# A change to a kernel

A Trainium2 kernel in raw Bass. Each change is traced through the code before it is run; then its result is given, and at the end why.

## The inputs

From the reference program:

~~~python
D_MODEL = 1024
BATCH = 1
SEQ = 256
DEPTH = 2
N_A = DEPTH // 2
PLE_DIM = 256
NORM_EPS = 1e-6
L2_EPS = 1e-6
GDN_QK_HEADS = 8
GDN_V_HEADS = 16
GDN_HEAD_DIM = 128
GDN_CONV = 4
GDN_CHUNK = 64
GDN_QK_W = GDN_QK_HEADS * GDN_HEAD_DIM
GDN_V_W = GDN_V_HEADS * GDN_HEAD_DIM
GDN_CONV_W = 2 * GDN_QK_W + GDN_V_W
GDN_IN_W = GDN_CONV_W + GDN_V_W + 2 * GDN_V_HEADS
NSA_HEADS = 16
NSA_GROUPS = 4
NSA_HEAD_DIM = 64
NSA_REP = NSA_HEADS // NSA_GROUPS
CMP_BLOCK = 32
CMP_STRIDE = 16
CMP_HIDDEN = 256
SEL_BLOCK = 64
SEL_TOPK = 16
WINDOW = 512
Q_BLOCK = 128
FORCED_SCORE = 1e4
NSA_Q_W = NSA_HEADS * NSA_HEAD_DIM
NSA_QG_W = NSA_Q_W + 3 * NSA_HEADS
NSA_KV_W = 6 * NSA_GROUPS * NSA_HEAD_DIM
FFN_HIDDEN = ((8 * D_MODEL + 3 * 256 - 1) // (3 * 256)) * 256
kernel_name = "yoco_gdn_nsa_hybrid"
_drawn_inputs = setup_inputs
def setup_inputs(seed: int = 0) -> dict:
    key = jax.random.key(seed)
    ks = jax.random.split(key, 24)
    f32 = jnp.float32
    n_b = DEPTH - N_A
    def nrm(k, shape, fan_in):
        return jax.random.normal(k, shape, f32) * (fan_in ** -0.5)
    def gain(k, shape):
        return 1.0 + 0.05 * jax.random.normal(k, shape, f32)
    dt = jnp.exp(jax.random.uniform(ks[10], (N_A, GDN_V_HEADS), f32, math.log(1e-3), math.log(1e-1)))
    return {
        "x": jax.random.normal(ks[0], (BATCH, SEQ, D_MODEL), f32),
        "p": jax.random.normal(ks[1], (DEPTH, BATCH, SEQ, PLE_DIM), f32),
        "mix_pre_norm": gain(ks[2], (DEPTH, D_MODEL)),
        "mix_post_norm": gain(ks[3], (DEPTH, D_MODEL)),
        "ffn_pre_norm": gain(ks[4], (DEPTH, D_MODEL)),
        "ffn_post_norm": gain(ks[5], (DEPTH, D_MODEL)),
        "gdn_w_in": nrm(ks[6], (N_A, D_MODEL, GDN_IN_W), D_MODEL),
        "gdn_conv_w": nrm(ks[7], (N_A, GDN_CONV, GDN_CONV_W), GDN_CONV),
        "gdn_a_log": jnp.log(jax.random.uniform(ks[8], (N_A, GDN_V_HEADS), f32, 1.0, 16.0)),
        "gdn_dt_bias": dt + jnp.log(-jnp.expm1(-dt)),
        "gdn_o_norm": gain(ks[9], (N_A, GDN_HEAD_DIM)),
        "gdn_w_out": nrm(ks[11], (N_A, GDN_V_W, D_MODEL), GDN_V_W),
        "kv_norm": gain(ks[12], (D_MODEL,)),
        "kv_w": nrm(ks[13], (D_MODEL, NSA_KV_W), D_MODEL),
        "cmp_pos": 0.1 * jax.random.normal(ks[14], (2, CMP_BLOCK, NSA_HEAD_DIM), f32),
        "cmp_w1": nrm(ks[15], (2, CMP_BLOCK * NSA_HEAD_DIM, CMP_HIDDEN), CMP_BLOCK * NSA_HEAD_DIM),
        "cmp_w2": nrm(ks[16], (2, CMP_HIDDEN, NSA_HEAD_DIM), CMP_HIDDEN),
        "nsa_w_qg": nrm(ks[17], (n_b, D_MODEL, NSA_QG_W), D_MODEL),
        "nsa_w_o": nrm(ks[18], (n_b, NSA_Q_W, D_MODEL), NSA_Q_W),
        "ffn_w_in": nrm(ks[19], (DEPTH, D_MODEL, 2 * FFN_HIDDEN), D_MODEL),
        "ffn_w_out": nrm(ks[20], (DEPTH, FFN_HIDDEN, D_MODEL), FFN_HIDDEN),
        "ple_w_in": nrm(ks[21], (DEPTH, PLE_DIM, D_MODEL), PLE_DIM),
        "ple_w_gate": nrm(ks[22], (DEPTH, D_MODEL, D_MODEL), D_MODEL),
    }
def setup_inputs(seed=0):
    import zlib
    import numpy as np
    out = dict(_drawn_inputs(seed))
    spreads = {}
    factors = {}
    for name, (base, spread) in spreads.items():
        noise = np.random.default_rng([zlib.crc32(name.encode()), seed]).standard_normal(out[name].shape)
        drawn = base * np.exp(spread * noise) if base else spread * noise
        out[name] = __import__('jax').numpy.asarray(drawn.astype(out[name].dtype))
    for name, factor in factors.items():
        out[name] = (out[name] * factor).astype(out[name].dtype)
    return out
~~~

## The kernel

This version passes the check below. Parts that the changes do not touch are left out, as marked.

~~~python
from contextlib import ExitStack
import concourse.bass as bass
from concourse import mybir
P = 128
T = 256
TT = T // P
DM = 1024
KD = DM // P
HK, HV, HD = 8, 16, 128
CONVW = (2 * HK + HV) * HD
FFN = 2816
KF = FFN // P
# ... lines 13 to 16 left out
UW = 256
# ... lines 18 to 29 left out
STAGES = [("qkv", 8), ("z", 4), ("gout", 4), ("fin0", 11), ("fout0", 6), ("pin0", 1), ("gate0", 2),
          ("kv", 3), ("q", 2), ("wo", 2), ("fin1", 11), ("fout1", 6), ("pin1", 1), ("gate1", 2)]
PAIRS = {s[0]: s[1] for s in STAGES}
U0 = {}
_u = 0
for _n, _p in STAGES:
    U0[_n] = _u
# ... lines 37 to 41 left out
RING_OFF = 160
FLIPPED = ("gate0", "kv", "q", "wo", "fin1", "fout1", "pin1")
def place(stage, q):
    if stage.startswith("pin"):
        return 1 if stage in FLIPPED else 0
    return 1 - q if stage in FLIPPED else q
# ... lines 48 to 53 left out
def build(nc, x, p, mix_pre_norm, mix_post_norm, ffn_pre_norm, ffn_post_norm, gdn_w_in, gdn_conv_w, gdn_a_log,
          gdn_dt_bias, gdn_o_norm, gdn_w_out, kv_norm, kv_w, cmp_pos, cmp_w1, cmp_w2, nsa_w_qg, nsa_w_o,
          ffn_w_in, ffn_w_out, ple_w_in, ple_w_gate, out):
    with ExitStack() as ctx:
# ... lines 58 to 61 left out
        raw = sb("w_raw", [P, 2, 8 * UW])
        whi = sb("w_hi", [P, 2, 8 * UW], F32R)
        wlo = sb("w_lo", [P, 2, 8 * UW], F32R)
# ... lines 65 to 189 left out
            names = "abcd"[:len(shape)]
            return v.rearrange(f"p ({' '.join(names)}) -> p {' '.join(names)}", **dict(zip(names, shape))) \
                if len(shape) > 1 else v
        def over(ap, axis, n):
            shape = list(ap.shape)
            shape.insert(axis, n)
            return ap.unsqueeze(axis).to_broadcast(shape)
        def gain(col, k):
            return vecs[:, col + k:col + k + 1]
        MIXPRE, MIXPOST, FFNPRE, FFNPOST, KVN, ONORM, POS = (0, 8), (16, 24), (32, 40), (48, 56), 64, 72, 96
        landed = [sem("landed0"), sem("landed1")]
        ring = landed + [sem(f"ring{i}") for i in range(2, RING)]
        S = {}
        for name in ("wt_act wt_dve hi_done lo_done hi_first lo_first unit_done x_in x_in1 w_first vec0_in vec_in small_in gain_in "
                     "cst_pool cst_dve mixg_ps mixg_sb xn_act xn_dve xt_ps h_ready "
                     "h_sq sq_ready root_done rpost_done xhi_done xlo_done vec_ps vec_sb pre_root rcol_done rb_ps rpre_done "
                     "res_ps res_sb ss_b fin_ps tr_ps ht_ps g_ps ple_m kv_ps v_sb kv_sb q_sb tk_ps tk_sb ba_ps ba_dve ba_act "
                     "tap_done conv_dve conv_extra conv_done silu_done l2_sq sum_ps sum_sb sumt_ps l2_dve l2_root cum_ps cum_act cum_dve "
                     "gtri_done kq_ps dA_ps dA_ex dQ_ps dQ_ex eq_ps eq_ex a_sb qk_sb qdec_sb kt_ps ktok_sb vt_ps bv_sb w_init "
                     "y_ps y_sb t_ps t_sb ap_sb wp_sb zq_hi zq_lo hi_half wq_hi mk_dve p0_act mx0_dve z_ps w_upd u_ps vn_sb fv_sb s_ps s_sb ks_ps r1_sb o_ps o_sb o_sq on_dve on_root on_rec ot_sb "
                     "ot_ps ohi_done olo_done zs_sb "
                     "sg_done hid_done fhi_done flo_done pt_ps phi_done plo_done sgm_done "
                     "ablk_act ablk_dve pts_act w1_in hid_ps hb_sb hid_sb kc_ps kc_sb "
                     "gt_ps gt_dve gt_done cs_ps cs_dve cs_act pct_ps pct_sb fx_dve "
                     "sc_ps mx_dve p_act rl_dve pw_dve ptr_ps av_ps ahi alo out_st").split():
            S[name] = sem(name)
        def block_copies(copy, v, done):
            for par in range(2):
                for e in range(2):
                    src = ckv[64 * e:64 * e + 64, v].rearrange("p t (n c r) -> p c t n r", c=8, r=2)[:, :, :, :, par]
                    dst = ablk[64 * par:64 * par + 64, v, :, 0:60].rearrange("p c (t e n) -> p c t e n", t=2, e=2)
                    for half in range(2):
                        for t in range(2):
                            last = copy(dst[:, 8 * half:8 * half + 8, t, e, :], src[:, :, t, half:half + NC], *cargs(v))
                        last.then_inc(done, 1)
# ... lines 225 to 230 stand in the diff
            return ap.rearrange("p h (m e b) -> p h m e b", e=2, b=b)[:, :, :, 0, :]
        def o_low(head):
            j, n = divmod(head, 4)
            return 2 * j + n if n < 2 else HK + 2 * j + n - 2
        def ring_raw(u):
            s = u % RING
            return raw[:, s, :] if s < 2 else gdn[:, 2048 * (s - 2):2048 * (s - 1)]
        def ring_count(u):
            return 32 * (u // RING) + (16 if u % RING == 0 else 32)
        block = ctx.enter_context(nc.Block())
        win = gdn_w_in[0].rearrange("(k p) n -> p k n", p=P)
        wout = gdn_w_out[0].rearrange("(k p) n -> p k n", p=P)
        fin = [ffn_w_in[i].rearrange("(k p) (s n) -> p k s n", p=P, s=2) for i in range(2)]
        fout = [ffn_w_out[i].rearrange("(k p) n -> p k n", p=P) for i in range(2)]
        pin = [ple_w_in[i].rearrange("(k p) n -> p k n", p=P) for i in range(2)]
        pgt = [ple_w_gate[i].rearrange("(k p) n -> p k n", p=P) for i in range(2)]
        wkv = kv_w.rearrange("(k p) n -> p k n", p=P)
        wvv = kv_w.rearrange("(k p) (s n) -> p k s n", p=P, s=3)
        wqg = nsa_w_qg[0].rearrange("(k p) n -> p k n", p=P)
        wwo = nsa_w_o[0].rearrange("(k p) n -> p k n", p=P)
        def source(stage, i, q):
            cols = bass.ds(i * (2 * UW) + q * UW, UW)
            if stage == "qkv":
                return win[:, :, cols]
            return wqg[:, :, cols]
        def wide_source(stage, u):
            if stage == "z":
                return win[:, 4 * (u % 2):4 * (u % 2) + 4, CONVW + (u // 2) * NW:CONVW + (u // 2 + 1) * NW]
            if stage == "gout":
                return wout[:, 4 * (u % 4):4 * (u % 4) + 4, (u // 4) * NW:(u // 4 + 1) * NW]
            if stage[:4] == "fout":
                k = sum(FOUT_K[:u % 6])
                return fout[int(stage[4])][:, k:k + FOUT_K[u % 6], (u // 6) * NW:(u // 6 + 1) * NW]
            w = wwo if stage == "wo" else pgt[int(stage[4])]
            return w[:, 4 * (u % 2):4 * (u % 2) + 4, (u // 2) * NW:(u // 2 + 1) * NW]
# ... lines 266 to 268 left out
        def _(sp):
            def halves(q, dst, src, n):
                for e in range(2):
                    part = slice(0, n // 2) if e == 0 else slice(n // 2, n)
                    sp.dma_start(dst[:, part, :], src[:, part, :]).then_inc(landed[q], 16)
            def pairs(q, src):
                dst = raw[:, q, :].rearrange("p (k s n) -> p k s n", s=2, n=UW)
                for e in range(2):
                    sp.dma_start(dst[:, :, e, :], src[:, :, e, :]).then_inc(landed[q], 16)
            def load(stage, i, q):
                halves(q, raw[:, q, :].rearrange("p (k n) -> p k n", n=UW), source(stage, i, q), KD)
            def load_wide(stage, u):
                n = unit_width(stage, u)
                if stage.startswith("pin"):
                    halves(u, raw[:, u, 0:n].rearrange("p (k n) -> p k n", n=NW),
                           pin[int(stage[3])][:, u, :].rearrange("p (c n) -> p c n", n=NW), 2)
                    return
                halves(u % 2, raw[:, u % 2, 0:n].rearrange("p (k n) -> p k n", n=NW), wide_source(stage, u), n // NW)
            def load_fin(layer, i, q):
                pairs(q, fin[layer][:, 4 * q:4 * q + 4, :, bass.ds(i * UW, UW)])
            def load_kv(u):
# ... lines 290 to 292 left out
                halves(u % 2, raw[:, u % 2, :].rearrange("p (k n) -> p k n", n=UW), kv_source(u), KD)
            sp.dma_start(h[:, 0, :], x[0, 0:P, :]).then_inc(S["x_in"], 16)
            sp.dma_start(h[:, 1, :], x[0, P:T, :]).then_inc(S["x_in1"], 16)
            first = raw[:, 0, :].rearrange("p (k n) -> p k n", n=UW)
            sp.dma_start(first[:, 0:4, :], source("qkv", 0, 0)[:, 0:4, :]).then_inc(S["w_first"], 16)
            sp.dma_start(first[:, 4:8, :], source("qkv", 0, 0)[:, 4:8, :]).then_inc(landed[0], 16)
            for u in range(1, 2 * PAIRS["qkv"]):
                if u >= RING:
                    sp.wait_ge(S["lo_done"], u - RING + 1)
                dst, src = ring_raw(u).rearrange("p (k n) -> p k n", n=UW), source("qkv", u // 2, u % 2)
                for part in (slice(0, 4), slice(4, 8)):
                    sp.dma_start(dst[:, part, :], src[:, part, :]).then_inc(ring[u % RING], 16)
            def stream(stage):
                for u in range(2 * PAIRS[stage]):
                    sp.wait_ge(S["lo_done"], U0[stage] + u - 1)
                    load_wide(stage, u)
            def ffn_weights(layer):
                with sp.Fori(0, PAIRS["fin0"]) as i:
                    for q in range(2):
                        sp.wait_ge(S["lo_done"], i * 2 + (U0[f"fin{layer}"] + q - 1))
# ... lines 313 to 318 left out
            for u in range(6):
                sp.wait_ge(S["lo_done"], U0["kv"] + u - 1)
                load_kv(u)
            for i in range(PAIRS["q"]):
                for q in range(2):
                    sp.wait_ge(S["lo_done"], U0["q"] + 2 * i + q - 1)
                    load("q", i, q)
            stream("wo")
# ... lines 327 to 334 left out
        def _(pool):
            g = nc.gpsimd
            def small_transfers():
                pool.wait_ge(landed[0], 16)
                pool.wait_ge(landed[1], 32)
# ... lines 340 to 347 left out
                for i in range(2):
                    pool.dma_start(ptok[:, i], p[i, 0].rearrange("(a p) d -> p a d", p=P)).then_inc(S["small_in"], 16)
                for n, row in ((0, mix_post_norm[0]), (1, ffn_post_norm[0])):
                    pool.dma_start(pgain[:, n, :], row.partition_broadcast(P)).then_inc(S["gain_in"], 16)
            n = [0]
            def sel(dst, src, op, fill, base, pattern, cm):
                if n[0]:
                    pool.wait_ge(S["cst_pool"], n[0])
                g.affine_select(out=dst, in_=src, compare_op=op, fill=fill, base=base, pattern=pattern,
                                channel_multiplier=cm).then_inc(S["cst_pool"], 1)
                n[0] += 1
            pool.wait_ge(S["cst_dve"], 2)
            sel(ident[:, :], ident[:, :], ALU.not_equal, 1.0, 0, [[-1, P]], 1)
            pool.wait_ge(S["cst_dve"], N_DCST)
            sel(tri_le[:, :], ones[:, :], ALU.is_ge, 0.0, 0, [[1, P]], -1)
            sel(tri_gt[:, :], ones[:, :], ALU.is_gt, 0.0, 0, [[-1, P]], 1)
            sel(identb[:, :], ident[:, :], ALU.is_ge, 0.0, 0, [[0, P]], 0)
            sel(causb[:, :], causb[:, :], ALU.is_ge, NEG, 0, [[-1, P]], 1)
            sel(cmask[:, :, :], cmask[:, :, :], ALU.is_ge, NEG, -31, [[P, TT], [-16, NC]], 1)
            for v in range(1, LV):
                b = 1 << v
                m = masks[:, v, :].rearrange("p (m b) -> p m b", b=b)
                sel(m, m, ALU.is_ge, 0.0, 0, [[-b, P // b], [0, b]], 1)
                sel(m, m, ALU.is_ge, 0.0, b - 1, [[b, P // b], [0, b]], -1)
            for base in (0, -P):
                sel(even0[:, :], even0[:, :], ALU.not_equal, 1.0, base, [[-1, P]], 2)
            sel(rmask[:, :], rmask[:, :], ALU.is_ge, 0.0, 0, [[-NC, NR]], 1)
            sel(rmask[:, :], rmask[:, :], ALU.is_ge, 0.0, NC - 1, [[NC, NR]], -1)
            assert n[0] == N_CST
            small_transfers()
            w1 = cmp_w1.rearrange("v (c p) n -> p v c n", p=P)
            for part in range(8):
                pool.wait_ge(S["unit_done"], U0["fin0"] + 2 * part + 2)
                pool.dma_start(pw1[:, part // 4, 4 * (part % 4):4 * (part % 4) + 4, :],
                               w1[:, part // 4, 4 * (part % 4):4 * (part % 4) + 4, :]).then_inc(S["w1_in"], 16)
# ... lines 383 to 388 stand in the diff
            def transpose(o, i):
                return nc.tensor.transpose(o, i, ident[:, :])
            def unit_products(q, b, xh, xl, tile, k, start, stop):
                o, col = bank(b, 2, T)[:, tile, :], k * UW + tile * P
                mm(o, whi[:, q, col:col + P], xh(k), start=start, stop=False, skip_group_check=True)
                mm(o, whi[:, q, col:col + P], xl(k), start=False, stop=False, skip_group_check=True)
                return mm(o, wlo[:, q, col:col + P], xh(k), start=False, stop=stop, skip_group_check=True)
            def stage_unit(name, q, xh, xl, i, b):
                pe.wait_ge(S["lo_done"], i * 2 + (U0[name] + q + 1))
                for tile in range(2):
                    for k in range(KD):
                        last = unit_products(place(name, q), b, xh, xl, tile, k, k == 0, k == KD - 1)
                last.then_inc(S["unit_done"], 1)
            def token_products(q, n, b, xs, a, kk, k0, first, end):
                hi, lo = xs(k0 + kk, a)
                o, w_h, w_l = bank(b, NW), whi[:, q, kk * NW:(kk + 1) * NW], wlo[:, q, kk * NW:(kk + 1) * NW]
                mm(o, hi, w_h, start=first and kk == 0, stop=False, skip_group_check=True)
                mm(o, hi, w_l, start=False, stop=False, skip_group_check=True)
                return mm(o, lo, w_h, start=False, stop=end and kk == n - 1, skip_group_check=True)
            def unit_by_k(q, n, banks, xs, k0, first, end, ready=None):
                for kk in range(n):
                    if ready:
                        ready(k0 + kk)
                    for a in range(TT):
                        last = token_products(q, n, banks[a], xs, a, kk, k0, first, end)
                last.then_inc(S["unit_done"], 1)
            def unit_by_token(q, n, banks, xs, k0, first, end, first_done=None, ready=None, between=None):
                for a in range(TT):
                    for kk in range(n):
                        if ready:
                            ready(k0 + kk, a)
                        last = token_products(q, n, banks[a], xs, a, kk, k0, first, end)
                    if a == 0:
                        if first_done:
                            last.then_inc(S[first_done], 1)
                        if between:
                            between()
                last.then_inc(S["unit_done"], 1)
# ... lines 427 to 434 left out
            def token(a):
                return slice(a * P, (a + 1) * P)
# ... lines 437 to 450 left out
            def post_stage(name, ks, banks, xs, ready=None, after_first=None):
                per = len(ks)
                for c in range(2):
                    for u in range(per):
                        pe.wait_ge(S["lo_done"], U0[name] + c * per + u + 1)
                        k0 = sum(ks[:u])
                        if u < per - 1:
                            unit_by_k(place(name, u % 2), ks[u], banks[c], xs, k0, u == 0, False, ready if c == 0 else None)
                        else:
                            unit_by_token(place(name, u % 2), ks[u], banks[c], xs, k0, u == 0, True, "res_ps",
# ... lines 461 to 463 left out
            def logit_rows(c0, n, b, hi_k, lo_k):
                o, cols = ps[0:n, b, 0:T], slice(c0, c0 + n)
# ... lines 466 to 500 left out
            for k in range(KD):
# ... lines 502 to 504 left out
                if k == 4:
                    pe.wait_ge(S["lo_done"], 1)
                for tile in range(2):
                    last = unit_products(0, QKV_BANKS[0], x_hi, x_lo, tile, k, k == 0 and tile == 0, k == KD - 1)
            last.then_inc(S["unit_done"], 1)
# ... lines 510 to 541 left out
            def delta(j):
# ... lines 543 to 569 left out
                def y_products(v, c):
# ... lines 571 to 577 left out
                    for n in range(2):
                        pair = slice(2 * n, 2 * n + 2)
# ... lines 580 to 603 left out
                def z_part(part):
                    q, kk = divmod(part, 4)
                    if kk < 3:
                        pe.wait_ge(S["zq_lo"], 3 * (2 * j + q) + kk + 1)
                    else:
                        pe.wait_ge(S["lo_done"], U0["z"] + 2 * j + q + 1)
# ... lines 610 to 613 left out
                    if kk == 3:
                        last.then_inc(S["unit_done"], 1)
# ... lines 616 to 697 left out
            def ffn_and_ple(layer):
# ... lines 699 to 710 left out
                def block_(i, par, before=None):
                    banks = (2 * par, 2 * par + 1)
                    pe.wait_ge(S["lo_done"], i * 2 + (U0[fin_] + 1))
                    unit_by_k(place(fin_, 0), 4, banks, x_tok, 0, True, False)
                    if before:
                        before()
                    pe.wait_ge(S["lo_done"], i * 2 + (U0[fin_] + 2))
                    unit_by_token(place(fin_, 1), 4, banks, x_tok, 4, False, True, "fin_ps")
# ... lines 719 to 723 left out
                pe.wait_ge(S["lo_done"], U0[fin_] + 1)
                unit_by_token(place(fin_, 0), 4, (0, 1), x_tok, 0, True, False, None, first_operand)
                pe.wait_ge(S["lo_done"], U0[fin_] + 2)
                unit_by_token(place(fin_, 1), 4, (0, 1), x_tok, 4, False, True, "fin_ps",
# ... lines 728 to 746 left out
                for u in range(2):
                    pe.wait_ge(S["lo_done"], U0[pin_] + u + 1)
                    for c in range(2):
                        for a in range(TT):
                            o, s, col = bank(4 + 2 * c + a, NW), place(pin_, u), u * DM + c * NW
                            mm(o, phl[:, u, token(a)], whi[:, s, col:col + NW], start=u == 0, stop=False, skip_group_check=True)
                            mm(o, phl[:, u, token(a)], wlo[:, s, col:col + NW], start=False, stop=False, skip_group_check=True)
                            last = mm(o, phl[:, 2 + u, token(a)], whi[:, s, col:col + NW], start=False, stop=u == 1,
                                      skip_group_check=True)
                    last.then_inc(S["unit_done"], 1)
                    turned_rows(u, hb + 4, gate_spot)
                g0 = x0 + 16
                for c in range(2):
                    for u in range(2):
                        pe.wait_ge(S["lo_done"], U0[gate_] + 2 * c + u + 1)
                        if u == 0:
                            pe.wait_ge(S["xlo_done"], g0 + (2, 4)[c])
                        unit_by_token(place(gate_, u), 4, ((2, 3), (0, 1))[c], x_tok, 4 * u, u == 0, u == 1, "g_ps" if u else None,
# ... lines 765 to 774 left out
            pe.wait_ge(S["lo_done"], U0["kv"] + 1)
            unit_by_token(place("kv", 0), 4, (2, 3), big_tok8, 0, True, False, None,
                          lambda k, a: pe.wait_ge(S["xlo_done"], 28 + k + 1), lambda: shared_turned(1))
            pe.wait_ge(S["lo_done"], U0["kv"] + 2)
            unit_by_token(place("kv", 1), 4, (2, 3), big_tok8, 4, False, True, "kv_ps",
# ... lines 780 to 825 left out
            halves = (slice(0, 64), slice(64, 128))
# ... lines 827 to 911 left out
            post_stage("wo", (4, 4), ((4, 5), (2, 3)), big_tok8, lambda k: pe.wait_ge(S["alo"], k + 1),
# ... lines 913 to 915 left out
        def _(act):
# ... lines 917 to 921 left out
            def split(stage, q, i=0):
                u = i * 2 + (U0[stage] + q)
# ... lines 924 to 926 left out
                else:
                    act.wait_ge(landed[q], i * 32 + (16 * U0[stage] + 16 + 16 * q - RING_OFF))
                if stage.startswith("pin"):
                    act.wait_ge(S["unit_done"], U0[stage] - 1)
                elif stage.startswith("gate") and q == 0 and isinstance(i, int) and i == 0:
                    act.wait_ge(S["unit_done"], U0[stage] - 2)
                elif not isinstance(u, int) or u >= 2:
                    act.wait_ge(S["unit_done"], u - 1)
                c0 = DM * q if stage.startswith("pin") else 0
                A(whi[:, place(stage, q), c0:c0 + n], ring_raw(u) if stage == "qkv" else raw[:, q, 0:n],
                  ACT.Copy).then_inc(S["hi_done"], 1)
            def split_halves(stage, q):
                act.wait_ge(landed[q], 16 * U0[stage] + 16 + 16 * q - RING_OFF)
                act.wait_ge(S["unit_done"], U0[stage] + q - 1)
                for part, done in ((slice(0, 2 * NW), "hi_half"), (slice(2 * NW, 4 * NW), "hi_done")):
                    A(whi[:, place(stage, q), part], raw[:, q, part], ACT.Copy).then_inc(S[done], 1)
# ... lines 943 to 958 left out
            def x_item(n, dst, src, scale=None):
                if n >= 2:
                    act.wait_ge(S["xlo_done"], n - 1)
                if scale is None:
                    A(dst, src, ACT.Copy).then_inc(S["xhi_done"], 1)
                else:
                    A(dst, src, ACT.Copy, scale=scale).then_inc(S["xhi_done"], 1)
# ... lines 966 to 970 left out
            def squares_of_y(n, name, banks, c, a):
                if a == 0:
                    act.wait_ge(S["res_ps"], 2 * n + c + 1)
                else:
                    act.wait_ge(S["unit_done"], U0[name] + PAIRS[name] * (c + 1))
# ... lines 976 to 1004 left out
            A(xn[:, 0, :], h[:, 0, :], ACT.Copy, scale=rcol[:, 0:1]).then_inc(S["xn_act"], 1)
            act.wait_ge(S["mixg_sb"], 1)
            for k in range(KD):
                act.wait_ge(S["xt_ps"], k + 1)
                A(xhi[:, k, :], bank((k + 1) % 8, T), ACT.Copy, scale=mixg[:, k:k + 1]).then_inc(S["xhi_done"], 1)
                if k == 1:
                    act.wait_ge(S["w_first"], 16)
                    A(whi[:, 0, 0:4 * UW], raw[:, 0, 0:4 * UW], ACT.Copy).then_inc(S["hi_first"], 1)
                if k == 3:
                    act.wait_ge(landed[0], 16)
                    A(whi[:, 0, 4 * UW:], raw[:, 0, 4 * UW:], ACT.Copy).then_inc(S["hi_done"], 1)
            split("qkv", 1)
            table(ACT.Silu)
            def taps(u):
                act.wait_ge(S["unit_done"], u + 1)
# ... lines 1020 to 1023 left out
                for n in range(2):
                    A(acc[:, u % 4, n, :], bank(QKV_BANKS[u % 4], 2, T)[:, n, :], ACT.Copy,
# ... lines 1026 to 1032 left out
            for u in range(14):
# ... lines 1034 to 1037 left out
                if u == 3:
                    act.wait_ge(S["small_in"], 16 * 9)
                    A(wtok[:, 0, :, 0:2 * HV], wba, ACT.Copy).then_inc(S["wt_act"], 1)
                    A(wtok[:, 0, :, 2 * HV:], wgt, ACT.Copy).then_inc(S["wt_act"], 1)
# ... lines 1042 to 1047 left out
            def quarter(u, part):
                q = u % 2
                if part == 0:
                    act.wait_ge(landed[q], 16 * (u - q) + 16 + 16 * q - RING_OFF)
                    act.wait_ge(S["unit_done"], u - 1)
                c4 = slice(part * 512, (part + 1) * 512)
                A(whi[:, q, c4], raw[:, q, c4], ACT.Copy).then_inc(S["hi_done" if part == 3 else "zq_hi"], 1)
            def z_quarter(m):
                if m < 32:
                    quarter(U0["z"] + m // 4, m % 4)
# ... lines 1058 to 1064 left out
            def delta(j):
                def turned(v, c):
                    act.wait_ge(S["t_ps"], 12 * j + 2 * (v - 1) + c + 1)
                    A(TTp[:, c], bank((5, 1)[c], 2, P), ACT.Copy).then_inc(S["t_sb"], 1)
                def w_packed(v, c):
                    act.wait_ge(S["w_upd"], 14 * j + 2 * (v - 1) + c + 1)
                    act.wait_ge(S["w_init"], 2 * j + c + 1)
                    A(Wp[:, c].rearrange("p n (h i) -> p (n h) i", i=64).rearrange("p h (m b) -> p h m b", b=1 << v),
                      even(W[:, c], 1 << v), ACT.Copy).then_inc(S["wp_sb"], 1)
                def a_packed(v):
# ... lines 1075 to 1078 left out
                    A(Ap[:, v % 2].rearrange("p h (m b) -> p h m b", b=1 << v),
                      even(dA.rearrange("p c h i -> p (c h) i"), 1 << v), ACT.Copy).then_inc(S["ap_sb"], 1)
                if j:
                    act.wait_ge(S["u_ps"], 2 * j)
                for c in range(2):
                    A(even(W[:, c], 1), even(over(ident[:, :], 1, 4), 1), ACT.Copy).then_inc(S["w_init"], 1)
# ... lines 1085 to 1091 left out
                A(ktok, bank(5, 2, 2, P), ACT.Copy).then_inc(S["ktok_sb"], 1)
# ... lines 1093 to 1109 left out
                A(Ss, bank(2, 4, P), ACT.Copy).then_inc(S["s_sb"], 1)
# ... lines 1111 to 1115 left out
                act.wait_ge(S["unit_done"], U0["z"] + 2 * j + 2)
# ... lines 1117 to 1128 left out
                else:
                    for part in range(4):
                        quarter(U0["gout"], part)
# ... lines 1132 to 1136 left out
            def o_out(c, j):
# ... lines 1138 to 1140 left out
                A(osb[:, c], bank((1, 3)[c], 4, P), ACT.Copy).then_inc(S["o_sb"], 1)
# ... lines 1142 to 1148 left out
            def o_split_hi_part(j, banks):
                for half in range(2):
                    act.wait_ge(S["ot_ps"], 2 * j + half + 1)
                    A(osplit[:, 2 * HK + 4 * j + 2 * half:2 * HK + 4 * j + 2 * half + 2, :], bank(banks[half], 2, T), ACT.Copy,
# ... lines 1153 to 1161 left out
            def ffn_and_ple(layer):
# ... lines 1163 to 1169 left out
                def silu_part(i, par, a):
                    if a == 0:
                        act.wait_ge(S["fin_ps"], i + (blocks + 1))
                    else:
                        act.wait_ge(S["unit_done"], i * 2 + (U0[fin_] + 2))
                    A(sil[:, par, a, :], bank(2 * par + a, 2, T)[:, 0, :], ACT.Silu,
                      scale=rcol[:, a:a + 1]).then_inc(S["sg_done"], 1)
                def hidden_hi(i, par):
                    act.wait_ge(S["tr_ps"], i + (blocks + 1))
                    A(big[:, bass.ds(i * 2, 2), :], bank(4 + par, 2, T), ACT.Copy).then_inc(S["fhi_done"], 1)
# ... lines 1180 to 1199 left out
                def extra(u):
                    if u == 2:
                        hidden_hi(10, 0)
                    if u == 3:
                        act.wait_ge(S["pt_ps"], layer + 1)
                        A(phl[:, 0:2, :], bank(6, 2, T), ACT.Copy).then_inc(S["phi_done"], 1)
# ... lines 1206 to 1214 left out
                def sigmoid(c, a):
                    if a == 0:
                        act.wait_ge(S["g_ps"], 2 * layer + c + 1)
                    else:
                        act.wait_ge(S["unit_done"], U0[gate_] + 2 * c + 2)
# ... lines 1220 to 1243 left out
            A(vtk[:, 0], bank(2, 2, T), ACT.Copy, scale=rcol[:, 0:1]).then_inc(S["v_sb"], 1)
            split("kv", 1, 1)
            A(vtk[:, 1], bank(3, 2, T), ACT.Copy, scale=rcol[:, 1:2]).then_inc(S["v_sb"], 1)
            act.wait_ge(S["rb_ps"], 1)
            A(rpre[:, :], bank(1, T), ACT.Copy).then_inc(S["rpre_done"], 1)
            A(rq, bank(1, T), ACT.Copy, scale=ND ** -0.5).then_inc(S["rpre_done"], 1)
# ... lines 1250 to 1260 left out
                for e in range(2):
                    A(hid[:, v, e, :], bank(4 + v, 2, 61)[:, e, 0:60], ACT.Silu, bias=cb[:, v, e:e + 1]).then_inc(S["hid_sb"], 1)
            split("q", 0, 1)
            split("q", 1, 1)
            act.wait_ge(S["gt_dve"], 2)
            A(gates[:, :, :], gates[:, :, :], ACT.Sigmoid).then_inc(S["gt_done"], 1)
            table(ACT.Exp)
            def cmp_exp(hf):
                act.wait_ge(S["cs_dve"], 9 * hf + 4)
                A(cs[:, hf], cs[:, hf], ACT.Exp).then_inc(S["cs_act"], 1)
            def cmp_copy(hf, b):
                act.wait_ge(S["pct_ps"], hf + 1)
                A(pct[0:60, 2 * hf:2 * hf + 2, :], ps[0:60, b, 0:512].rearrange("p (a b) -> p a b", a=2),
                  ACT.Copy).then_inc(S["pct_sb"], 1)
            def exps(p):
                for e in range(2):
                    i, s1, s0 = 2 * (p % 2) + e, bank(2 + 2 * e, 2, T), bank(3 + 2 * e, 2, P)
                    act.wait_ge(S["mx0_dve"], 2 * p + e + 1)
                    if p >= 2:
                        act.wait_ge(S["ptr_ps"], 4 * p + 2 * e - 6)
                    for b in range(2):
                        last = A(pr0[:, p % 2, e, b, :], s0[:, b, :], ACT.Exp, bias=hst[:, i, 1, b:b + 1],
                                 accum_out=hst[:, i, 2, b:b + 1])
                    last.then_inc(S["p0_act"], 1)
                    act.wait_ge(S["mx_dve"], 2 * p + e + 1)
                    for b in range(2):
                        last = A(pr1[:, p % 2, e, b, :], s1[:, b, :], ACT.Exp, bias=hst[:, i, 1, 2 + b:3 + b],
                                 accum_out=hst[:, i, 2, 2 + b:3 + b])
                    last.then_inc(S["p_act"], 1)
            def turned(p, e):
                if p >= 2:
                    act.wait_ge(S["av_ps"], p - 1)
                for b in range(2):
                    act.wait_ge(S["ptr_ps"], 4 * p + 2 * e + b + 1)
                    A(pts[:, p % 2, e, b], bank(6 + b, 3, P), ACT.Copy).then_inc(S["pts_act"], 1)
# ... lines 1296 to 1308 stand in the diff
            turned(0, 1)
            exps(1)
            cmp_copy(0, 0)
            for p in range(1, 8):
# ... lines 1313 to 1320 stand in the diff
                if p == 3:
                    cmp_copy(1, 7)
                if p < 7:
                    exps(p + 1)
                if p == 1:
                    cmp_exp(1)
            out_hi(7)
            post(2, "wo", ((4, 5), (2, 3)), "fin1")
            ffn_and_ple(1)
        @block.vector
        def _(dve):
            V = nc.vector
            stt = V.scalar_tensor_tensor
# ... lines 1334 to 1346 stand in the diff
                s = place(stage, q)
                last = V.tensor_tensor(wlo[:, s, cols], raw[:, q, cols], whi[:, s, cols], ALU.subtract)
                if part:
                    last.then_inc(S["lo_done"], 1)
            for t, v in ((rows, 0.0), (ident[:, :], 0.0), (epsc[:, 0:1], EPS), (epsc[:, 1:2], 1.0), (ones[:, :], 1.0),
                         (causb[:, :], 0.0), (cmask[:, :, :], 0.0), (kcz[:, :, :, :], 0.0), (rmask[:, :], 1.0),
                         (masks[:, :, :], 1.0), (even0[:, :], 0.0), (selt[:, :], 0.0)):
                V.memset(t, v).then_inc(S["cst_dve"], 1)
            dve.wait_ge(S["cst_dve"], N_DCST)
            V.memset(selt[:, 15:16], 1.0).then_inc(S["cst_dve"], 1)
            def rstd(n):
                dve.wait_ge(S["pre_root"], n)
                V.reciprocal(rcol[:, :], rcol[:, :]).then_inc(S["rcol_done"], 1)
            def x_item(n, dst, src, hi, scale=None):
                dve.wait_ge(S["xhi_done"], n + 1)
                if scale is None:
                    V.tensor_tensor(dst, src, hi, ALU.subtract).then_inc(S["xlo_done"], 1)
                else:
                    stt(out=dst, in0=src, scalar=scale, in1=hi, op0=ALU.mult, op1=ALU.subtract).then_inc(S["xlo_done"], 1)
            dve.wait_ge(S["mixg_ps"], 1)
            V.tensor_copy(mixg[:, :], bank(0, 16)).then_inc(S["mixg_sb"], 1)
            rstd(1)
            dve.wait_ge(S["rcol_done"], 1)
            dve.wait_ge(S["x_in1"], 16)
            V.tensor_scalar(xn[:, 1, :], h[:, 1, :], rcol[:, 1:2], None, ALU.mult).then_inc(S["xn_dve"], 1)
            dve.wait_ge(S["mixg_sb"], 1)
            for k in range(KD):
                x_item(k, xlo[:, k, :], bank((k + 1) % 8, T), xhi[:, k, :], mixg[:, k:k + 1])
                if k == 1:
                    dve.wait_ge(S["hi_first"], 1)
                    V.tensor_tensor(wlo[:, 0, 0:4 * UW], raw[:, 0, 0:4 * UW], whi[:, 0, 0:4 * UW],
                                    ALU.subtract).then_inc(S["lo_first"], 1)
                if k == 3:
                    dve.wait_ge(S["hi_done"], 1)
                    V.tensor_tensor(wlo[:, 0, 4 * UW:], raw[:, 0, 4 * UW:], whi[:, 0, 4 * UW:],
                                    ALU.subtract).then_inc(S["lo_done"], 1)
# ... lines 1383 to 1387 left out
            def conv(u):
                s, n0 = u % 4, 4 * u
                dve.wait_ge(S["tap_done"], 2 * u + 2)
                for m, j in enumerate((2, 1, 0)):
                    for n in range(2):
                        if m:
                            dve.wait_ge(S["conv_dve"], n0 + 2 * (m - 1) + n + 1)
                        late = acc[:, s, n, 3 - j:]
                        stt(out=late, in0=bank(QKV_BANKS[s], 2, T)[:, n, 0:T - 3 + j], scalar=cw[:, j, 2 * u + n:2 * u + n + 1],
                            in1=late, op0=ALU.mult, op1=ALU.add).then_inc(
# ... lines 1398 to 1454 left out
            for u in range(15):
# ... lines 1456 to 1460 left out
                if u == 4:
                    for n, (cols, w) in enumerate(((slice(0, 2 * HV), wba), (slice(2 * HV, 80), wgt))):
                        dve.wait_ge(S["wt_act"], n + 1)
                        V.tensor_tensor(wtok[:, 1, :, cols], w, wtok[:, 0, :, cols], ALU.subtract).then_inc(S["wt_dve"], 1)
# ... lines 1465 to 1477 left out
            def quarter(u, part):
                q = u % 2
                if part == 3:
                    dve.wait_ge(S["hi_done"], u + 1)
                else:
                    dve.wait_ge(S["zq_hi"], 3 * (u - U0["z"]) + part + 1)
                c4 = slice(part * 512, (part + 1) * 512)
                V.tensor_tensor(wlo[:, q, c4], raw[:, q, c4], whi[:, q, c4],
                                ALU.subtract).then_inc(S["lo_done" if part == 3 else "zq_lo"], 1)
            def z_quarter(m):
                if m < 32:
                    quarter(U0["z"] + m // 4, m % 4)
# ... lines 1490 to 1492 left out
            def delta(j):
# ... lines 1494 to 1508 left out
                def update(v, c):
# ... lines 1510 to 1515 left out
                    V.tensor_tensor(w, w if v else odd(over(ident[:, :], 1, 4), 1), z, ALU.subtract).then_inc(S["w_upd"], 1)
# ... lines 1517 to 1569 left out
                else:
                    for part in range(4):
                        quarter(U0["gout"], part)
# ... lines 1573 to 1590 left out
            def o_split_lo_part(j, banks):
                for half in range(2):
                    dve.wait_ge(S["ohi_done"], 2 * j + half + 1)
                    lo, hi = o_low(4 * j + 2 * half), 2 * HK + 4 * j + 2 * half
                    stt(out=osplit[:, lo:lo + 2, :], in0=bank(banks[half], 2, T), scalar=vecs[:, ONORM:ONORM + 1],
                        in1=osplit[:, hi:hi + 2, :], op0=ALU.mult, op1=ALU.subtract).then_inc(S["olo_done"], 1)
# ... lines 1597 to 1609 left out
            def post(n, name, banks, following, ready, extra=None, x_part=None):
# ... lines 1611 to 1627 left out
                for a in range(TT):
# ... lines 1629 to 1635 left out
                    for hh in range(2):
                        part = slice(hh * NW, (hh + 1) * NW)
# ... lines 1638 to 1641 left out
            def ffn_x_part(layer, a, ks):
                for k in ks:
                    tok = slice(a * P, (a + 1) * P)
                    x_item((8, 44)[layer] + (k // 4) * 8 + a * 4 + k % 4, xlo[:, k, tok],
                           bank(4 + 2 * a + k % 2, 4, P)[:, k // 2, :], xhi[:, k, tok], gain(FFNPRE[layer], k))
            def ffn_and_ple(layer):
# ... lines 1648 to 1655 left out
                def hidden_lo(i, par):
                    dve.wait_ge(S["fhi_done"], i + (blocks + 1))
                    V.tensor_tensor(big[:, bass.ds(i * 2 + KF, 2), :], bank(4 + par, 2, T), big[:, bass.ds(i * 2, 2), :],
                                    ALU.subtract).then_inc(S["flo_done"], 1)
# ... lines 1660 to 1679 left out
                def extra(u):
                    if u == 2:
                        hidden_lo(10, 0)
                    if u == 3:
                        dve.wait_ge(S["phi_done"], layer + 1)
                        V.tensor_tensor(phl[:, 2:4, :], bank(6, 2, T), phl[:, 0:2, :], ALU.subtract).then_inc(S["plo_done"], 1)
# ... lines 1686 to 1722 left out
            def times_row(dst, b, stage, u, row, done):
                dve.wait_ge(S["unit_done"], U0[stage] + u + 1)
# ... lines 1725 to 1732 left out
            for b in range(2):
                dve.wait_ge(S["unit_done"], U0["kv"] + 5 + b)
                for e in range(2):
                    src = slice(64 * e, 64 * e + 64)
# ... lines 1737 to 1768 left out
            def cmp_shifted(hf, b):
# ... lines 1770 to 1774 left out
                csw(V.tensor_tensor(csf, csf, over(m, 2, NC), ALU.subtract))
# ... lines 1776 to 1781 left out
                csw(V.reciprocal(l, l))
                dve.wait_ge(S["gt_done"], 1)
                g4 = gates[:, :, :].rearrange("p a (h b) -> p a h b", b=3)
                csw(V.tensor_tensor(w.rearrange("p (a h) -> p a h", a=TT), l.rearrange("p (a h) -> p a h", a=TT),
                                    g4[:, :, 8 * hf:8 * hf + 8, 0], ALU.mult))
                csw(V.tensor_tensor(csf, csf, over(w, 2, NC), ALU.mult))
            n_rl = [0]
            def weights(p, e):
                i, par, head = 2 * (p % 2) + e, p % 2, 2 * p + e
                dve.wait_ge(S["p_act"], 2 * p + e + 1)
                l = hst[:, i, 2, :]
                l2 = l.rearrange("p (a b) -> p a b", a=TT)
                V.reciprocal(l, l).then_inc(S["rl_dve"], 1)
                dve.wait_ge(S["rl_dve"], n_rl[0] + 1)
                stt(out=l2, in0=l2, scalar=1e30, in1=gates[:, :, 3 * head + 1:3 * head + 3], op0=ALU.min,
                    op1=ALU.mult).then_inc(S["rl_dve"], 1)
                n_rl[0] += 2
                dve.wait_ge(S["rl_dve"], n_rl[0])
                for b in range(2):
                    V.tensor_scalar(pr0[:, par, e, b, :], pr0[:, par, e, b, :], l[:, b:b + 1], None, ALU.mult)
                    V.tensor_scalar(pr1[:, par, e, b, :], pr1[:, par, e, b, :], l[:, 2 + b:3 + b], None,
                                    ALU.mult).then_inc(S["pw_dve"], 1)
            def out_lo(p):
                dve.wait_ge(S["ahi"], p + 1)
                V.tensor_tensor(big[:, KD + p, :], bank(p % 2, T), big[:, p, :], ALU.subtract).then_inc(S["alo"], 1)
            split("q", 0, 1)
            q_out(0)
            dve.wait_ge(S["gt_ps"], 1)
            for a in range(TT):
                V.tensor_scalar(gates[:, a, :], bank(7, TT, 3 * NH)[:, a, :], rcol[:, a:a + 1], None,
                                ALU.mult).then_inc(S["gt_dve"], 1)
            split("q", 1, 1)
            q_out(1)
            dve.wait_ge(S["kc_ps"], 2)
            for e in range(2):
# ... lines 1817 to 1833 stand in the diff
                                ALU.mult).then_inc(S["fx_dve"], 1)
            for t in range(TT):
                for e in range(2):
                    maxima(0, e, t)
            cmp_shifted(0, 6)
            weights(0, 0)
            weights(0, 1)
            q_out(2)
            for t in range(TT):
                for e in range(2):
                    maxima(1, e, t)
            cmp_weighted(0)
            q_out(3)
            for p in range(1, 8):
                weights(p, 0)
                if p < 7:
                    maxima(p + 1, 0, 0)
                    maxima(p + 1, 1, 0)
                weights(p, 1)
                if p < 7:
                    maxima(p + 1, 0, 1)
                    maxima(p + 1, 1, 1)
                if p == 1:
                    cmp_shifted(1, 1)
# ... lines 1858 to 1867 stand in the diff
    return nc
_INS = ["x", "p", "mix_pre_norm", "mix_post_norm", "ffn_pre_norm", "ffn_post_norm", "gdn_w_in", "gdn_conv_w",
        "gdn_a_log", "gdn_dt_bias", "gdn_o_norm", "gdn_w_out", "kv_norm", "kv_w", "cmp_pos", "cmp_w1", "cmp_w2",
        "nsa_w_qg", "nsa_w_o", "ffn_w_in", "ffn_w_out", "ple_w_in", "ple_w_gate"]
def kernel(**inputs):
    import numpy as np
    import concourse.bacc as bacc
    from concourse.bass_utils import run_bass_kernel_spmd
    nc = bacc.Bacc("TRN2", target_bir_lowering=False, num_devices=1)
    arrays, args = {}, []
    for name in _INS:
        a = np.ascontiguousarray(inputs[name])
        arrays[f"in_{name}"] = a
        args.append(nc.dram_tensor(f"in_{name}", a.shape, mybir.dt.from_np(a.dtype), kind="ExternalInput").ap())
    out = nc.dram_tensor("out_h", inputs["x"].shape, F32, kind="ExternalOutput").ap()
    build(nc, *args, out)
    r = run_bass_kernel_spmd(nc, [arrays], core_ids=[0])
    return r.results[0]["out_h"]
~~~

## The check

Each version is built for the chip and then run in the instruction-level simulator with its race detector on. The run must end, and the outputs must be finite and agree with the reference within bounds. A version can fail by a data race, a semaphore race, a deadlock, NaN or inf, wrong values, a read of memory that it has not written, or a refusal by the build. The simulator fills memory that was never written with NaN and refuses most reads of bytes that still belong to an earlier tile.

## Change 1, to the kernel above

~~~diff
--- before.py
+++ after.py
@@ -225,6 +225,9 @@
             copy(ablk[:, v, :, 60], vecs[:, POS + 16 * v:POS + 16 * v + 16], *cargs(v)).then_inc(done, 1)
         def cargs(v):
             return (ACT.Copy,) if v == 0 else ()
+        def splits_on_pool(stage, i):
+            late = ("wo", "fin1", "fout1", "pin1", "gate1")
+            return 2 if stage in late and not (stage == "wo" and i == 0) else 0
         def odd(ap, b):
             return ap.rearrange("p h (m e b) -> p h m e b", e=2, b=b)[:, :, :, 1, :]
         def even(ap, b):
@@ -383,6 +386,17 @@
             for n, row in ((0, mix_post_norm[1]), (1, ffn_post_norm[1])):
                 pool.wait_ge(S["res_sb"], 4 * n + 4)
                 pool.dma_start(pgain[:, n, :], row.partition_broadcast(P)).then_inc(S["gain_in"], 16)
+            for u in range(2):
+                s = place("wo", u)
+                pool.wait_ge(landed[u], 16 * U0["wo"] + 16 + 16 * u - RING_OFF)
+                pool.wait_ge(S["unit_done"], U0["wo"] + u - 1)
+                pool.wait_ge(S["lo_done"], U0["wo"] + u)
+                for part in range(4):
+                    c4 = slice(part * 512, (part + 1) * 512)
+                    g.tensor_copy(whi[:, s, c4], raw[:, u, c4]).then_inc(S["wq_hi"], 1)
+                    pool.wait_ge(S["wq_hi"], 4 * u + part + 1)
+                    last = g.tensor_tensor(wlo[:, s, c4], raw[:, u, c4], whi[:, s, c4], ALU.subtract)
+                last.then_inc(S["lo_done"], 1)
         @block.tensor
         def _(pe):
             mm = nc.tensor.matmul
@@ -1296,13 +1310,6 @@
             def out_hi(p):
                 act.wait_ge(S["av_ps"], p + 1)
                 A(big[:, p, :], bank(p % 2, T), ACT.Copy).then_inc(S["ahi"], 1)
-            def wo_quarter(m):
-                u, part = divmod(m, 4)
-                if part == 0:
-                    act.wait_ge(landed[u], 16 * U0["wo"] + 16 + 16 * u - RING_OFF)
-                    act.wait_ge(S["unit_done"], U0["wo"] + u - 1)
-                c4 = slice(part * 512, (part + 1) * 512)
-                A(whi[:, place("wo", u), c4], raw[:, u, c4], ACT.Copy).then_inc(S["hi_done" if part == 3 else "wq_hi"], 1)
             exps(0)
             cmp_exp(0)
             turned(0, 0)
@@ -1313,8 +1320,6 @@
                 if p > 1:
                     out_hi(p - 1)
                 turned(p, 0)
-                for m in ((0,), (1,), (2,), (3,), (4,), (5,), (6, 7))[p - 1]:
-                    wo_quarter(m)
                 turned(p, 1)
                 if p == 1:
                     out_hi(0)
@@ -1334,13 +1339,13 @@
             def split(stage, q, i=0):
                 u = i * 2 + (U0[stage] + q)
                 n = unit_width(stage, i * 2 + q) if isinstance(i, int) else 4 * NW
-                dve.wait_ge(S["hi_done"], u + 1)
+                dve.wait_ge(S["hi_done"], u + 1 - splits_on_pool(stage, i))
                 s, c0 = place(stage, q), DM * q if stage.startswith("pin") else 0
                 V.tensor_tensor(wlo[:, s, c0:c0 + n], ring_raw(u) if stage == "qkv" else raw[:, q, 0:n], whi[:, s, c0:c0 + n],
                                 ALU.subtract).then_inc(S["lo_done"], 1)
             def split_half(stage, q, part):
                 if part:
-                    dve.wait_ge(S["hi_done"], U0[stage] + q + 1)
+                    dve.wait_ge(S["hi_done"], U0[stage] + q + 1 - splits_on_pool(stage, 0))
                 else:
                     dve.wait_ge(S["hi_half"], (0 if stage == "fin0" else 2) + q + 1)
                 cols = slice(2 * NW * part, 2 * NW * (part + 1))
@@ -1817,17 +1822,6 @@
                 half = slice(64 * e, 64 * e + 64)
                 V.tensor_copy(kcz[half, :, e, :], ps[half, 6, 0:60].rearrange("p (g n) -> p g n", g=NG)).then_inc(S["kc_sb"], 1)
             V.tensor_copy(vrep[0:60], ps[0:60, 7, 0:256].rearrange("p (g d) -> p g d", g=NG)).then_inc(S["kc_sb"], 1)
-            def wo_quarter(m):
-                u, part = divmod(m, 4)
-                if part == 3:
-                    dve.wait_ge(S["hi_done"], U0["wo"] + u + 1)
-                else:
-                    dve.wait_ge(S["wq_hi"], 3 * u + part + 1)
-                c4 = slice(part * 512, (part + 1) * 512)
-                s = place("wo", u)
-                last = V.tensor_tensor(wlo[:, s, c4], raw[:, u, c4], whi[:, s, c4], ALU.subtract)
-                if part == 3:
-                    last.then_inc(S["lo_done"], 1)
             dve.wait_ge(S["kc_sb"], 3)
             for g in range(NG):
                 V.tensor_tensor(vz[0:60, g], over(vrep[0:60, g], 1, NR), over(rmask[0:60, :], 2, ND),
@@ -1858,10 +1852,6 @@
                 if p == 2:
                     cmp_weighted(1)
                 out_lo(p - 1)
-                if p >= 3:
-                    wo_quarter(p - 3)
-            for m in (5, 6, 7):
-                wo_quarter(m)
             out_lo(7)
             post(2, "wo", ((4, 5), (2, 3)), "fin1", 12, None, lambda a, ks: ffn_x_part(1, a, ks))
             ffn_and_ple(1)
~~~

### Trace

1. The hunks in order.
 - Helper `splits_on_pool(stage, i)`: returns 2 for wo with i other than 0 and for fin1, fout1, pin1 and gate1. It touches an index only.
 - Pool tail: a copy and a subtract for wo units 0 and 1 over `whi`, `wlo` and `raw`. It uses `landed`, `unit_done`, `lo_done` and `wq_hi`.
 - ACT: `wo_quarter` and its calls are removed. That drops 2 `hi_done` and 6 `wq_hi` increments.
 - DVE `split` and `split_half`: the `hi_done` thresholds are lowered by the helper.
 - DVE: `wo_quarter` and its calls are removed. That drops 2 `lo_done` increments.

2. Unit numbers. From STAGES, with two units per pair: qkv 0, z 16, gout 24, fin0 32, fout0 54, pin0 66, gate0 68, kv 72, q 78, wo 82, fin1 86. The wo units are 82 to 85. Pool takes 82 and 83; ACT and DVE keep 84 and 85.

3. Do the `hi_done` counts still match? ACT reaches 82 after unit 81, and its next increment, for unit 84, gives 83. DVE for unit 84 waits for 84 + 1 - 2 = 83. Unit 85 waits for 84, and fin1 unit 86 waits for 85. `split_half("fin1", q, 1)` waits for 86 + q + 1 - 2, which is 85 or 86, and these match. With a register `i`, `stage == "wo"` is false first, so no comparison is evaluated. The counts close.

4. Does Pool reach its new block? The instruction before it waits for `res_sb` 8, which the two layer-0 post stages supply at 4 each. The `w1` loop waits at most for `unit_done` 32 + 14 + 2 = 48. Neither depends on wo, so there is no cycle.

5. Pool trip u=0: s = `place("wo", 0)` = 1. It waits for `landed[0]` at 16*82 + 16 - 160 = 1168, `unit_done` at 81 and `lo_done` at 82. Unit 80 is q's even unit, also in slot 1, and `unit_done` 81 means its products are finished. `lo_done` 82 means DVE has finished reading `raw` and `whi` for units 80 and 81. Trip u=1: s = 0, with `landed[1]` at 1184, `unit_done` at 82 (unit 81, slot 0) and `lo_done` at 83. The slots are free and the data has landed.

6. Pool against itself. Each subtract reads the `whi` quarter of the copy before it. The copies increment `wq_hi` from 1 to 8, and `pool.wait_ge(S["wq_hi"], 4 * u + part + 1)` asks for 1..4 and then 5..8. Only Pool touches `wq_hi` now, because the ACT and DVE users left with `wo_quarter`. The subtracts of parts 0 to 2 carry no increment. Every instruction uses the same 128 partitions, and the Trainium skill (GPSIMD engine) has each core run its own share in sequence, so completion of the fourth on all cores covers the first three.

7. Operands. All are in SBUF and 512 wide, with no PSUM. The float32r output on Pool is a new pairing. The Trainium skill states no bar on it for an engine copy or subtract, and rounding of `whi` is compensated by `wlo`. Some risk of a build refusal stays, with no printed line that shows one.

8. Who increments `lo_done` now? Pool gives 83 and 84 (units 82 and 83), while DVE gives the values before and after. Before the change all increments around here came from one DVE queue. Is DVE's increment for unit 81 ordered before Pool's first? Yes, by `pool.wait_ge(S["lo_done"], U0["wo"] + u)` at 82.

9. Is Pool's second increment, for unit 83, ordered before DVE's increment for unit 84? The chain into unit 84 is as follows.
 - SP in `stream("wo")` at u=2 waits for `lo_done` 82 + 2 - 1 = 83, which is Pool's first increment, and loads `raw[:, 0]`.
 - PE in `post_stage("wo")`, c=0, u=0, waits for `lo_done` 83, multiplies unit 82 and raises `unit_done` to 83.
 - ACT `split("wo", 0, 1)` has u=84 and waits for `landed[0]` and for `act.wait_ge(S["unit_done"], u - 1)`, which is 83. It then raises `hi_done` to 83.
 - DVE waits for `hi_done` 83, subtracts and increments `lo_done`.
 Every link depends on Pool's first increment only. Nothing in it awaits Pool's unit 83.

10. What would the mixed order do? With Pool still inside unit 83 and `lo_done` at 83, DVE's unit-84 increment makes it 84. PE's wait for unit 83, `U0[name] + c * per + u + 1` = 84, then opens on the wrong increment and reads `wlo[:, 0]` half-written. SP's u=3 wait, 82 + 3 - 1 = 84, also opens and loads over `raw[:, 1]`, which Pool is reading. Two waits can thus be met by increments of different engines.

11. Could another link order them? The removed DVE `wo_quarter` provided the order through the queue. DVE's printed calls before `post(2, "wo", ...)` are `out_lo(7)` and the `weights` calls, which wait for `ahi`, `p_act` and `rl_dve`, none from Pool. The body of `post` on ACT and DVE is left out. If ACT first took the squares of column half 0, its `res_ps` wait would follow PE's `lo_done` 84 and supply the order. The wait of `split` itself, `unit_done` 83, does not. In practice Pool finishes long before the attention heads end, so values would likely be right, but that is timing and not an order.

12. Unit 85: ACT waits for `unit_done` 84, which PE raises only after its `lo_done` 84 wait. That is ordered if the wait itself is sound. Later stages have DVE as the sole incrementer.

13. Weighing. Counts, slots and buffers close, and no deadlock shows. The open place is the pair of unordered `lo_done` increments, Pool's for unit 83 and DVE's for unit 84, with the waits at 84 of PE and SP between them. A race detector that follows orders would report it on the semaphore before any memory conflict, since the likely timing gives none. The forecast is a semaphore race, held back by the unprinted order inside `post`.

Verdict before the run: it fails with a semaphore race (chance of passing: 35 in 100).

### Result

The version failed with a semaphore race.

~~~text
SemaphoreRace: DVE (I-8603) increments semaphore 109:lo_done from 84 to 85 and is not ordered after SP (I-273)'s wait for it >= 84, which can be met by Pool (I-495) (incremented it to 84) and also by this update: on hardware the wait may pass after either.
~~~

## Trying a fix

Steps 9 and 10 found this fault. SP (I-273) is the u=3 wait for `lo_done` 84, Pool (I-495) is the increment for unit 83, and DVE (I-8603), 84 to 85, is likely unit 84. DVE needs a wait for Pool's second increment before `post` begins.

~~~diff
--- before.py
+++ after.py
@@ -1854,4 +1854,5 @@
                 out_lo(p - 1)
             out_lo(7)
+            dve.wait_ge(S["lo_done"], U0["wo"] + 2)
             post(2, "wo", ((4, 5), (2, 3)), "fin1", 12, None, lambda a, ks: ffn_x_part(1, a, ks))
             ffn_and_ple(1)
~~~

The wait asks for 82 + 2 = 84, which only Pool's two increments can supply before DVE moves on. Every later DVE increment is then ordered after those that the waits at 83 and 84 counted. In its new block Pool needs from the other engines only `landed`, `unit_done` 82 and earlier `lo_done` values, so no cycle appears. No count or buffer changes. The remaining risk is a `hi_done` threshold in the left-out body of `post`, or a second fault hidden by this one. Chance of passing: 84 in 100.

The patched version passed the check.

The run confirms that one wait for `lo_done` 84 removes the reported race and that no second fault stops this check; the patched version was not run on a chip. The patch cures the fault and keeps the work on Pool. It gives up some freedom: DVE enters `post` only after Pool's unit 83. A wait inside DVE's `split`, just before unit 84's subtract, would likely also serve, but `post`'s body is left out.

## Why change 1 failed

The deciding rule is that of the message: an increment that a wait did not count, and that could otherwise help to meet it, must be ordered after that wait or after the increments that it counted. DVE's increment for unit 84 was ordered after neither. In the first kernel all these increments came from one DVE queue, in order.

On hardware the results could be wrong if Pool lagged (not run): SP would load over `raw[:, 1]`, which Pool still reads, and PE's equal wait would open on an unfinished `wlo[:, 0]`.

The trace in hindsight. Steps 9 and 10 decided it. Recounted, the unit numbers, `landed` 1168 and 1184, the `hi_done` thresholds 83 to 86 and `wq_hi` 1 to 8 hold.

Step 11 rested on the left-out body of `post` and kept open whether ACT's squares came first; the result settles that no such order held. Its list of DVE's printed calls before `post` is incomplete: `maxima`, `cmp_shifted`, `cmp_weighted` and `q_out` stand there too, some with left-out bodies. Step 4's `res_sb` supply also rests on left-out lines. Step 7's doubt about float32r on Pool is settled for the build and the simulator, because the patched version keeps those instructions and passes.

To carry over. When part of a counting semaphore's increments moves from one engine to another, check at each handover, back as well as forth, that the next engine's first increment is ordered after the previous engine's last, or after every wait that it could otherwise help to meet, and not just after an earlier increment.
